# A change to a kernel

A Trainium2 kernel in Tile for eight cores. Each change is traced through the code before it is run; then its result is given, and at the end why.

## The inputs

From the reference program:

~~~python
D_MODEL = 1024
BATCH = 1
SEQ = 1024
DEPTH = 1
CTX_LEN = 256
GRID_W = 64
ATTN_HEADS = 4
ATTN_HEAD_DIM = 64
ATTN_V_DIM = 2 * ATTN_HEAD_DIM
ATTN_QK_W = ATTN_HEADS * 2 * ATTN_HEAD_DIM
ATTN_V_W = ATTN_HEADS * ATTN_V_DIM
CONV_W = 512
CONV_K = 3
MIX_W = ATTN_V_W + CONV_W
PROJ_W = 2 * ATTN_QK_W + ATTN_V_W + 3 * CONV_W
Q_BLOCK = 128
ROPE_BASE = 10000.0
ROT_AXIS = ATTN_HEAD_DIM // 2
N_EXPERTS = 16
CAP_FACTOR = 2
D_EXPERT = 1024
EPS = 1e-6
kernel_name = "hybrid_diffattn_shortconv_ecmoe_dit"
_drawn_inputs = setup_float32
def setup_float32(seed: int = 0) -> dict:
    key = jax.random.key(0)
    ks = jax.random.split(key, 24)
    f32 = jnp.float32
    nrm = lambda k, shape, s: jax.random.normal(k, shape, f32) * s
    gain = lambda k: 1.0 + 0.05 * jax.random.normal(k, (DEPTH, D_MODEL), f32)
    return {
        "x": nrm(ks[0], (BATCH, SEQ, D_MODEL), 1.0),
        "c": nrm(ks[1], (BATCH, D_MODEL), 1.0),
        "ctx": nrm(ks[2], (BATCH, CTX_LEN, D_MODEL), 1.0),
        "c_ctx": nrm(ks[3], (D_MODEL,), 1.0),
        "w_ada": nrm(ks[4], (DEPTH, D_MODEL, 6 * D_MODEL), 0.5 * D_MODEL ** -0.5),
        "b_ada": nrm(ks[5], (DEPTH, 6 * D_MODEL), 0.01),
        "norm_pre_mix": gain(ks[6]),
        "norm_post_mix": gain(ks[7]),
        "norm_pre_ffn": gain(ks[8]),
        "norm_post_ffn": gain(ks[9]),
        "w_in": nrm(ks[10], (DEPTH, D_MODEL, PROJ_W), D_MODEL ** -0.5),
        "conv_w": nrm(ks[11], (DEPTH, CONV_K, CONV_W), CONV_K ** -0.5),
        "lambda_q1": nrm(ks[12], (DEPTH, ATTN_HEAD_DIM), 0.1),
        "lambda_k1": nrm(ks[13], (DEPTH, ATTN_HEAD_DIM), 0.1),
        "lambda_q2": nrm(ks[14], (DEPTH, ATTN_HEAD_DIM), 0.1),
        "lambda_k2": nrm(ks[15], (DEPTH, ATTN_HEAD_DIM), 0.1),
        "subln_g": 1.0 + 0.05 * jax.random.normal(ks[16], (DEPTH, ATTN_V_DIM), f32),
        "w_out": nrm(ks[17], (DEPTH, MIX_W, D_MODEL), MIX_W ** -0.5),
        "w_router": nrm(ks[18], (DEPTH, D_MODEL, N_EXPERTS), D_MODEL ** -0.5),
        "w_gate": nrm(ks[19], (DEPTH, N_EXPERTS, D_MODEL, D_EXPERT), D_MODEL ** -0.5),
        "w_up": nrm(ks[20], (DEPTH, N_EXPERTS, D_MODEL, D_EXPERT), D_MODEL ** -0.5),
        "w_down": nrm(ks[21], (DEPTH, N_EXPERTS, D_EXPERT, D_MODEL), D_EXPERT ** -0.5),
    }
def setup_float32(seed=0):
    import zlib
    import numpy as np
    out = dict(_drawn_inputs(seed))
    spreads = {}
    factors = {'norm_post_ffn': 3.813,
     'lambda_q1': 2.726,
     'lambda_q2': 8.0,
     'lambda_k2': 3.059,
     'subln_g': 3.413}
    for name, (base, spread) in spreads.items():
        noise = np.random.default_rng([zlib.crc32(name.encode()), seed]).standard_normal(out[name].shape)
        drawn = base * np.exp(spread * noise) if base else spread * noise
        out[name] = __import__('jax').numpy.asarray(drawn.astype(out[name].dtype))
    for name, factor in factors.items():
        out[name] = (out[name] * factor).astype(out[name].dtype)
    return out
def setup_inputs():
    return {k: jnp.asarray(v).astype(jnp.bfloat16) for k, v in setup_float32(0).items()}
~~~

## The kernel

This version passes the check below. Parts that the changes do not touch are left out, as marked.

~~~python
import math
import numpy as np
from concourse.libnrt import PhysicalAddress
from concourse.replica_groups import get_dma_mask_from_physical, logical_to_physical_core_id
from concourse import mybir, bass
dt = mybir.dt
AX = mybir.AxisListType.X
ALU = mybir.AluOpType
AF = mybir.ActivationFunctionType
BF, FH, F32 = dt.bfloat16, dt.float16, dt.float32
M8 = ("core_a", "core_b", "hbm")
M4 = ("core_a", "core_b")
EPS = 1e-6
def input_shard_spec():
    return {
        "w_gate": (None, M8, None, None),
        "w_up": (None, M8, None, None),
        "w_down": (None, M8, None, None),
        "w_ada": (None, None, M8),
        "b_ada": (None, M8),
        "conv_w": (None, None, M4),
    }
def _consts():
    p = np.arange(128)
    ident = np.eye(128)
    R = np.zeros((128, 128))
# ... lines 27 to 33 left out
    iota = np.tile(np.arange(128) - 1000.0, (128, 1))
# ... lines 35 to 38 left out
    c16 = np.concatenate([ident, R, tri, ones, iota, mask, np.tile(np.array([0.0, 1.0, 1.0, 0.0]), (128, 1))], 1).astype(np.float16)
    rows = 16
    row = np.repeat(np.arange(rows), 64).astype(np.float64)
    col = np.tile(np.arange(64), rows).astype(np.float64)
# ... lines 43 to 48 left out
    E = np.zeros((48, 16, 128))
# ... lines 50 to 53 left out
def kernel(tc, ins, outs):
    nc = tc.nc
    out = outs[0]
    G = [list(range(8))]
    V, S, P, T, D = nc.vector, nc.scalar, nc.gpsimd, nc.tensor, nc.sync
# ... lines 59 to 62 left out
    def after(late, early):
        tc.add_manual_dep(late.ins, early.ins.name, mybir.DependencyInfo(mybir.DependencyClass.Sync, mybir.DependencyReason.DATA),
                          reason="issue order")
# ... lines 66 to 68 left out
    with tc.sbuf_pool(name="sb", bufs=1) as sb, tc.sbuf_pool(name="wk", bufs=2) as wk, \
            tc.psum_pool(name="pa", bufs=2) as pa, tc.psum_pool(name="pb", bufs=2) as pb, \
            tc.psum_pool(name="pc", bufs=2) as pc:
        def A(name):
            return pa.tile([128, 1024], F32, name=name, tag="a")
        def B(name):
            return pb.tile([128, 512], F32, name=name, tag="b")
        def C(name):
            return pc.tile([128, 512], F32, name=name, tag="c")
        vec = sb.tile([32, 128], BF, name="vec")
        V.memset(vec[:], 0.0)
        s2t = sb.tile([128, 8192], BF, name="s2t", tag="s2")
        wada = s2t[:, 0:6144].rearrange("p (k n) -> p k n", k=8)
        xcT = s2t[:, 6144:8192].rearrange("p (k n) -> p k n", k=8)
        c16 = sb.tile([128, 648], FH, name="c16")
        S.preload_act_table_set("silu_and_others")
        S.dma_start(out=vec[0:8, :], in_=ins["c"][0, :].rearrange("(k p) -> k p", p=128))
        S.dma_start(out=vec[8:16, :], in_=ins["c_ctx"][:].rearrange("(k p) -> k p", p=128))
        S.dma_start(out=vec[16:22, :], in_=ins["b_ada"][0, :].rearrange("(k p) -> k p", p=128))
        S.dma_start(out=vec[22:30, :], in_=ins["norm_pre_mix"][0, :].rearrange("(k p) -> k p", p=128))
        D.dma_start(out=c16[:, 0:128], in_=c16_d[:, 0:128])
# ... lines 90 to 92 left out
        xown = sb.tile([128, 1024], BF, name="xown")
        D.dma_start(out=xown[:], in_=ins["x"][0, bass.ds(pid * 128, 128), :])
        for k in range(4, 8, 2):
            D.dma_start(out=wada[:, k:k + 2], in_=wsrc[:, k:k + 2])
        vecb = sb.tile([32, 128], BF, name="vecb")
        P.memset(vecb[:], 0.0)
        def load_vecb():
            D.dma_start(out=vecb[0:8, :], in_=ins["norm_pre_ffn"][0, :].rearrange("(k p) -> k p", p=128))
            D.dma_start(out=vecb[8:9, :], in_=ins["subln_g"][:, :])
            D.dma_start(out=vecb[9:17, :], in_=ins["norm_post_mix"][0, :].rearrange("(k p) -> k p", p=128))
            D.dma_start(out=vecb[17:25, :], in_=ins["norm_post_ffn"][0, :].rearrange("(k p) -> k p", p=128))
            D.dma_start(out=vecb[25:28, :], in_=ins["conv_w"][0, :, :])
        lam4 = sb.tile([128, 4, 64], BF, name="lam4")
        xn = sb.tile([128, 10, 1024], BF, name="xn", tag="s1")
        wraw = sb.tile([128, 8, 6, 128], BF, name="wraw", tag="s3")
        wi = ins["w_in"][0].rearrange("(k p) (s n) -> p k s n", p=128, n=512)
        def load_x(i):
            return D.dma_start(out=xn[:, i:i + 2], in_=ins["x"][0, i * 128:(i + 2) * 128, :].rearrange("(i p) d -> p i d", p=128))
        def load_w(s):
            return D.dma_start(out=wraw[:, :, s, :], in_=wi[:, :, s, bass.ds(h * 128, 128)])
# ... lines 113 to 117 left out
        cs = sb.tile([128, 2, 1088], FH, name="cs", tag="cmp")
        D.dma_start(out=cs[:, :, 0:1024], in_=cs_d[:, :, :])
        load_w(0)
        D.dma_start(out=c16[:, 128:256], in_=c16_d[:, 128:256])
        D.dma_start(out=xn[:, 8:10], in_=ins["ctx"][0].rearrange("(i p) d -> p i d", p=128))
# ... lines 123 to 129 left out
        e48 = sb.tile([48, 256], FH, name="e48")
        D.dma_start(out=e48[:], in_=e48_d[:, bass.ds(pid * 256, 256)])
        wr = sb.tile([128, 8, 16], BF, name="wr")
        D.dma_start(out=wr[:], in_=ins["w_router"][0].rearrange("(k p) e -> p k e", p=128))
        wo = sb.tile([128, 8, 1024], BF, name="wo", tag="s7")
# ... lines 135 to 138 left out
        def load_experts(group, gate=None):
            for nm, e, k0, k1 in group:
                if (nm, e) not in wts:
                    lst, tag = {"w_gate": (wg, (None, "s3")), "w_up": (wu, (None, "s4")), "w_down": (wd, ("s2", "s5"))}[nm]
                    wts[nm, e] = sb.tile([128, 8, 1024], BF, name=f"{nm}{e}", tag=tag[e] or f"{nm}{e}")
# ... lines 144 to 153 left out
        ones_t = sb.tile([128, 128], FH, name="ones_t")
# ... lines 155 to 157 left out
        identb = sb.tile([128, 128], BF, name="identb")
        V.tensor_copy(identb[:], ident)
        epst = sb.tile([128, 1], F32, name="epst")
        V.memset(epst[:], EPS)
        onesb = sb.tile([128, 1], BF, name="onesb")
        P.memset(onesb[:], 1.0)
        def rms_rstd(dst, ms, w=1):
            m = sb.tile([128, w], F32, name=f"ms{nc_[0]}")
            nc_[0] += 1
            S.activation(m[:], ms, AF.Ln, bias=epst[:])
            return S.activation(dst, m[:], AF.Exp, scale=-0.5)
        nc_ = [0]
        def warm(n, rhs=None):
            pw = A("pw")
            for i in range(n):
                i_ = T.matmul(pw[:, 0:512], lhsT=identb[:], rhs=xn[:, 0, 0:512] if rhs is None else rhs, start=True, stop=True)
            return i_
# ... lines 175 to 177 left out
        csil = sb.tile([128, 2, 8], FH, name="csil")
# ... lines 179 to 183 left out
        cols = sb.tile([128, 64], F32, name="cols")
# ... lines 185 to 193 left out
        pay = sb.tile([128, 14], F32, name="pay")
        V.memset(pay[:, 13:14], 0.0)
        junk = sb.tile([128, 1024], BF, name="junk")
        S.activation(junk[:], xown[:], AF.Square, scale=1 / 32, accum_out=pay[:, 12:13])
        V.tensor_tensor(pay[:, 0:12].rearrange("p (j v) -> p j v", v=2), pm[:, 0:12].rearrange("p (j v) -> p j v", v=2),
                        cols[:, 16:22].unsqueeze(2).broadcast_to([128, 6, 2]), op=ALU.add)
        modr = sb.tile([128, 8, 14], F32, name="modr")
        with tc.collective(replica_groups=G, shared_outs=[modr[:]], sems=1) as cc:
            inc = cc.remote_dma_broadcast_einops(modr[:], pay[:], remote_sem=cc.sems[0], repeat="R p f -> S p R f")
            cc.wait_inc(cc.sems[0], inc, acquire=[modr[:]])
        xT = sb.tile([128, 8, 1092], BF, name="xT", tag="s4")
        P.memset(xT[:, :, 0:1], 0.0)
        P.memset(xT[:, :, 1025:1092], 0.0)
        xps = {}
        def xpose(i):
            pt = B(f"xt{i}") if i % 2 == 0 or i > 7 else C(f"xt{i}")
            xps[i] = pt[:].bitcast(BF).rearrange("p (k t) -> p k t", k=8)
            for k in range(8):
                T.transpose(xps[i][:, k, :], xn[:, i, k * 128:(k + 1) * 128], identb[:])
        def xevac(i):
            dst = xT[:, :, 1 + i * 128:1 + (i + 1) * 128] if i < 8 else xcT[:, :, (i - 8) * 128:(i - 7) * 128]
            if i % 2 == 0:
                V.tensor_copy(dst, xps[i])
            else:
                S.copy(dst, xps[i])
        s5t = sb.tile([128, 8192], FH, name="s5t", tag="s5")
        wp = s5t[:, 0:6144].rearrange("p (s k n) -> p s k n", k=8, s=6)
        wc = s5t[:, 6144:8192].rearrange("p (s k n) -> p s k n", k=8, s=2)
        wr2 = wraw[:].rearrange("p k s n -> p s k n")
        def scale_pool(dst, src, v, halves=2):
            for a_ in range(halves):
                n_ = dst.shape[1] // halves
                ks = slice(a_ * n_, (a_ + 1) * n_)
                i_ = P.tensor_tensor(dst[:, ks], src[:, ks], s1[:, ks, v:v + 1].broadcast_to([128, n_, 128]), op=ALU.mult)
                if pscale:
                    after(i_, pscale[-1])
                pscale.append(i_)
        def scale_w1(s, v=0, E=V):
            for k in range(8):
                dst = wp[:, s, k] if v == 0 else wc[:, s - 1, k]
                if E is S:
                    i_ = S.activation(dst, wr2[:, s, k], AF.Copy, scale=s1[:, k, v:v + 1])
                    if i_q:
                        after(i_, i_q[0])
# ... lines 238 to 244 left out
        bias = sb.tile([128, 12], F32, name="bias")
        def bias_cols(secs):
            pbias = B("pbias")
            for s in secs:
                for k in range(8):
                    T.matmul(pbias[:, 2 * s:2 * s + 2], lhsT=wr2[:, s, k], rhs=shv[:, k, :],
                             start=s == secs[0] and k == 0, stop=k == 7, skip_group_check=True)
            lo, hi = 2 * min(secs), 2 * max(secs) + 2
            def done():
                V.tensor_copy(bias[:, lo:hi], pbias[:, lo:hi])
            return done
        def view(t_, off, w):
            return t_[:, bass.ds(off, 1024)].rearrange("p (c t) -> p c t", t=128)[:, :, 0:w]
        P0 = par * 64
        mod = sb.tile([128, 8, 12], F32, name="mod")
        mv = mod[:].rearrange("p r (j v) -> p (r j) v", v=2)
        ss = sb.tile([128, 10], F32, name="ss")
        rstd = sb.tile([128, 10], F32, name="rstd")
        s1 = sb.tile([128, 8, 2], F32, name="s1v")
        shv = sb.tile([128, 8, 2], FH, name="shv")
        shb = sb.tile([128, 2, 128], FH, name="shb", tag="OT")
        drstd = sb.tile([128, 10, 128], FH, name="drstd", tag="ds2")
        rsb = sb.tile([128, 1348], FH, name="rsb", tag="hte0")
        csr = sb.tile([128, 2, 1088], FH, name="csr", tag="csr")
# ... lines 269 to 272 left out
        kT = [sb.tile([128, 1280], FH, name="kA", tag="kt"), sb.tile([128, 1280], FH, name="kB", tag="yb")]
        qT = [sb.tile([128, 512], FH, name="qA"), sb.tile([128, 512], FH, name="qB")]
        for m in range(2):
            P.memset(kT[m][64 - m * 64:128 - m * 64, :], -64.0)
        ab = sb.tile([128, 2, 1024], FH, name="ab", tag="t4y")
        abq = sb.tile([128, 2, 8, 64], FH, name="abq", tag="abq")
        btk = sb.tile([128, 2, 1024], FH, name="btk", tag="t4h")
        btq = sb.tile([128, 2, 8, 64], FH, name="btq", tag="sl0")
        def angles(hf):
            sl = slice(hf * 512, (hf + 1) * 512)
            for a_ in range(2):
                V.tensor_tensor(ab[:, a_, sl], pks[hf][:, 0:512], csr[:, a_, sl], op=ALU.mult)
        pks = []
        def proj_k(hf):
            pks.append(A("pk"))
            for k in range(8):
                T.matmul(pks[hf][:, 0:512], lhsT=wp[:, 1, k], rhs=xT[:, k, 1 + hf * 512:1 + (hf + 1) * 512],
                         start=k == 0, stop=k == 7)
        def rotate(dst, bt, ab_):
            pr = C("pr")
            for n_, (l_, r_) in enumerate(((ident, bt[0]), (Rm, bt[1]), (ident, ab_[0]), (Rm, ab_[1]))):
                T.matmul(pr[:], lhsT=l_, rhs=r_, start=n_ == 0, stop=n_ == 3)
            for m in range(2):
                i_ = S.copy(dst[m], pr[m * 64:m * 64 + 64, :])
            return i_
        ET = mybir.EngineType
        with tc.manual_schedule(engines={ET.PE, ET.Activation, ET.DVE}):
            xpose(0)
            xpose(1)
# ... lines 302 to 305 left out
            V.scalar_tensor_tensor(s1[:], mv[:, 8:16, :], 1.0, cols[:, 22:30].unsqueeze(2).broadcast_to([128, 8, 2]),
                                   op0=ALU.add, op1=ALU.mult)
            V.tensor_copy(shv[:], mv[:, 0:8, :])
            scale_w1(1)
# ... lines 310 to 319 left out
            for hf in range(2):
                T.matmul(px[:, hf * 512:(hf + 1) * 512], lhsT=ones,
                         rhs=drstd[:, hf * 4:(hf + 1) * 4].rearrange("p i t -> p (i t)"), start=True, stop=True)
            S.copy(rsb[:, 1:1025], px[:])
            xpose(5)
            xevac(4)
# ... lines 326 to 342 left out
            for i in range(2):
                S.activation(junk[:], xn[:, 8 + i], AF.Square, scale=1 / 32, accum_out=ss[:, 8 + i:9 + i])
            rms_rstd(rstd[:, 8:10], ss[:, 8:10], 2)
            scale_w1(1, 1, S)
# ... lines 347 to 372 left out
        sh2 = sb.tile([128, 8], F32, name="sh2v")
        P.tensor_copy(sh2[:], mv[:, 24:32, 0])
        PT = sb.tile([128, 2, 5, 1024], FH, name="PT", tag="s1")
        mxp = [sb.tile([128, 128], BF, name=f"mxp{qh}") for qh in range(2)]
        mx3 = [sb.tile([128, 4, 3], F32, name=f"mx3{qh}") for qh in range(2)]
        for t_ in mxp:
            P.memset(t_[:], 0.0)
        def rowmax(qh, pi, ql):
            n0, n1 = ((0, 512), (512, 1024), (1024, 1280))[pi]
            qt = qh * 2 + ql
            ps = A("ps1")
            for m in range(2):
                r0 = m * 64
                i_ = T.matmul(ps[:, m * 512:m * 512 + n1 - n0], lhsT=qT[m][r0:r0 + 64, qt * 128:(qt + 1) * 128], rhs=kT[m][r0:r0 + 64, n0:n1],
                         start=True, stop=True)
            V.reduce_max(mx3[qh][:, ql:4:2, pi], ps[:].rearrange("p (m x) -> p m x", m=2)[:, :, 0:n1 - n0], axis=AX)
            return i_
        def maxcols(qh):
            for m in range(2):
                V.reduce_max(mxp[qh][:, 64 - m * 64 + 2 * qh:64 - m * 64 + 2 * qh + 2], mx3[qh][:, 2 * m:2 * m + 2, :], axis=AX)
        def maxrows(qh):
            pmt = B("pmt")
            pmtb = pmt[:].bitcast(BF)[:, 0:128]
            T.transpose(pmtb, mxp[qh][:], identb[:])
            for m in range(2):
                hs = slice(64 - m * 64, 128 - m * 64)
                V.tensor_tensor(qT[m][hs, qh * 256:(qh + 1) * 256].rearrange("p (a b) -> p a b", a=2),
                                pmtb[hs, :].unsqueeze(1).broadcast_to([64, 2, 128]),
                                mask[hs, 2 * qh:2 * qh + 2].unsqueeze(2).broadcast_to([64, 2, 128]), op=ALU.mult)
        pos_, o1s, so, ro = {}, {}, {}, {}
        def scores(qh, kp):
            st = A("st")
            for k2 in range(2):
                kt = kp * 2 + k2
                for m in range(2):
                    T.matmul(st[:, m * 512 + k2 * 256:m * 512 + (k2 + 1) * 256], lhsT=kT[m][:, kt * 128:(kt + 1) * 128],
                             rhs=qT[m][:, qh * 256:(qh + 1) * 256], start=True, stop=True)
            S.activation(PT[:, qh, kp], st[:], AF.Exp, scale=0.125)
        def values(qh, kp):
            if kp == 0:
                pos_[qh] = [C("po"), C("po")]
            for k2 in range(2):
                kt = kp * 2 + k2
                for ql in range(2):
                    for m in range(2):
                        off = m * 512 + k2 * 256 + ql * 128
                        T.matmul(pos_[qh][ql][:, m * 256:m * 256 + 129], lhsT=PT[:, qh, kp, off:off + 128], rhs=vv[:, vidx[kt], 0:129],
                                 start=kt == 0 and m == 0, stop=kt == 9, skip_group_check=True)
        def combine_maps(qh):
            so[qh] = sb.tile([128, 2], F32, name=f"so{qh}")
            ro[qh] = sb.tile([128, 2], F32, name=f"ro{qh}")
            o1s[qh] = []
            rcs = [sb.tile([128, 2], F32, name=f"rc{qh}{ql}") for ql in range(2)]
            o0s = []
            for ql in range(2):
                p_ = pos_[qh][ql]
                V.reciprocal(rcs[ql][:], p_[:].rearrange("p (m f) -> p m f", m=2)[:, :, 128])
                o0 = wk.tile([128, 128], F32, name="o0", tag="o0")
                o0s.append(o0)
                if qh == 1:
                    S.activation(o0[:], p_[:, 0:128], AF.Copy, scale=rcs[ql][:, 0:1])
                else:
                    V.tensor_scalar(o0[:], p_[:, 0:128], rcs[ql][:, 0:1], None, op0=ALU.mult)
            for ql in range(2):
                V.tensor_scalar(rcs[ql][:, 1:2], rcs[ql][:, 1:2], nlam[:], None, op0=ALU.mult)
            for ql in range(2):
                o1 = sb.tile([128, 128], F32, name=f"o1{qh}{ql}", tag=f"o1t{ql}")
                V.scalar_tensor_tensor(o1[:], pos_[qh][ql][:, 256:384], rcs[ql][:, 1:2], o0s[ql][:], op0=ALU.mult, op1=ALU.add)
                o1s[qh].append(o1)
        def subln_a(qh):
            for ql in range(2):
                S.activation(junk[:, 0:128], o1s[qh][ql][:], AF.Square, scale=128 ** -0.5, accum_out=so[qh][:, ql:ql + 1])
            rms_rstd(ro[qh][:], so[qh][:], 2)
        def subln_b(qh):
            ons = []
            for ql in range(2):
                on = wk.tile([128, 128], FH, name="on", tag="on")
                V.tensor_scalar(on[:], o1s[qh][ql][:], ro[qh][:, ql:ql + 1], None, op0=ALU.mult)
                ons.append(on)
            pot = B("pot")
            poth = pot[:].bitcast(FH)[:, 0:256]
            for ql in range(2):
                tail_pe.append(T.transpose(poth[:, ql * 128:(ql + 1) * 128], ons[ql][:], ident))
            V.tensor_scalar(snd[:, 4 * qh:4 * qh + 4, 0, :], poth.rearrange("p (c t) -> p c t", t=64), sg[:], None, op0=ALU.mult)
        tail_pe = []
        bvb = sb.tile([128, 2, 128], FH, name="bvb", tag="wk2")
        vsrc = sb.tile([128, 5, 130], FH, name="vsrc", tag="snd")
        snd = sb.tile([128, 8, 2, 64], FH, name="snd", tag="snd")
        P.memset(vsrc[:, :, 128:130], 1.0)
        rown = sb.tile([128, 5], F32, name="rown")
        P.tensor_copy(rown[:, 0:4], rstd[:, bass.ds(par * 4, 4)])
        P.tensor_copy(rown[:, 4:5], rstd[:, bass.ds(par + 8, 1)])
        vall = sb.tile([128, 8, 650], FH, name="vall", tag="w_up0")
        vv = sb.tile([128, 10, 130], FH, name="vv", tag="sl1")
        vidx = [0, 1, 2, 3, 5, 6, 7, 8, 4, 9]
        def value_bias():
            pbv = C("pbv")
            T.matmul(pbv[:, 0:256], lhsT=ones, rhs=shb[:].rearrange("p a b -> p (a b)"), start=True, stop=True)
            S.copy(bvb[:].rearrange("p a b -> p (a b)"), pbv[:, 0:256])
        def value_rows(i):
            pvv = C("pvv")
            for k in range(8):
                if i < 4:
                    T.matmul(pvv[:, 0:128], lhsT=xT[:, k, bass.ds(par * 512 + 1 + i * 128, 128)], rhs=wp[:, 2, k], start=k == 0, stop=k == 7)
                else:
                    T.matmul(pvv[:, 0:128], lhsT=xcT[:, k, bass.ds(par * 128, 128)], rhs=wc[:, 1, k], start=k == 0, stop=k == 7)
            S.activation(vsrc[:, i, 0:128], pvv[:, 0:128], AF.Copy, scale=rown[:, i:i + 1])
            if i:
                i_add.append(add_bias(i))
        def add_bias(i):
            return P.tensor_tensor(vsrc[:, i, 0:128], vsrc[:, i, 0:128], bvb[:, 0 if i < 4 else 1], op=ALU.add)
        def value_exchange():
            with tc.collective(replica_groups=G, shared_outs=[vall[:]], sems=1) as cc:
                inc = cc.remote_dma_broadcast_einops(vall[:], vsrc[:].rearrange("p a b -> p (a b)"), remote_sem=cc.sems[0],
                                                     repeat="R p f -> S p R f")
                cc.wait_inc(cc.sems[0], inc, acquire=[vall[:]])
        gx = sb.tile([128, 4, 8, 66], FH, name="gx", tag="t4h")
        gcn, xcn, gbn, uu = gx[:, 0], gx[:, 1], gx[:, 2, :, 0:64], gx[:, 3]
        def conv_gx(s, dstt, hf):
            pg = B("pg")
            pg3 = pg[:, 0:264].rearrange("p (c t) -> p c t", t=66)
            dst = dstt[:, hf * 4:hf * 4 + 4]
            for k in range(8):
                T.matmul(pg3, lhsT=wp[:, s, k], rhs=view(xT[:, k], P0, 66)[:, hf * 4:hf * 4 + 4, :], start=k == 0, stop=k == 7)
            S.copy(dst, pg3)
            i_ = P.tensor_tensor(dst, dst, view(rsb, P0, 66)[:, hf * 4:hf * 4 + 4], op=ALU.mult)
            after(i_, i_pool[-1])
            i_pool.append(i_)
        def conv_gb(k0, k1):
            if k0 == 0:
                pgb_.append(B("pgb"))
            pgb3 = pgb_[0][:].rearrange("p (c t) -> p c t", t=64)
            for k in range(k0, k1):
                T.matmul(pgb3, lhsT=wp[:, 3, k], rhs=view(xT[:, k], P0 + 1, 64), start=k == 0, stop=k == 7, skip_group_check=True)
        pgb_ = []
        def conv_gbn():
            pgb3 = pgb_[0][:].rearrange("p (c t) -> p c t", t=64)
            V.tensor_tensor(gbn, pgb3, view(rsb, P0 + 1, 64), op=ALU.mult)
        yy = sb.tile([128, 2, 8, 64], F32, name="yy", tag="t4y")
        def conv_uu():
            V.tensor_scalar(xcn, xcn, bias[:, 10:11], None, op0=ALU.add)
            V.scalar_tensor_tensor(uu, gcn, bias[:, 8:9], xcn, op0=ALU.add, op1=ALU.mult)
            P.tensor_tensor(uu[:, 0, 0:1], uu[:, 0, 0:1], c16[:, bass.ds(644 + par * 2, 1)], op=ALU.mult)
            i_uu = P.tensor_tensor(uu[:, 7, 65:66], uu[:, 7, 65:66], c16[:, bass.ds(645 + par * 2, 1)], op=ALU.mult)
            i_pool.append(i_uu)
        def conv_taps():
            y0, y1 = yy[:, 0], yy[:, 1]
            V.tensor_scalar(y0, uu[:, :, 0:64], cols[:, 55:56], None, op0=ALU.mult)
            V.scalar_tensor_tensor(y1, uu[:, :, 1:65], cols[:, 56:57], y0, op0=ALU.mult, op1=ALU.add)
            V.scalar_tensor_tensor(y0, uu[:, :, 2:66], cols[:, 57:58], y1, op0=ALU.mult, op1=ALU.add)
        def conv_out():
            V.scalar_tensor_tensor(snd[:, :, 1, :], gbn, bias[:, 6:7], yy[:, 0], op0=ALU.add, op1=ALU.mult)
        gcol = sb.tile([128, 2, 8], F32, name="gcol")
        s2 = sb.tile([128, 8], F32, name="s2v")
        wrs = sb.tile([128, 8, 16], F32, name="wrs")
        wgs = sb.tile([128, 8, 16], F32, name="wgs", tag="wk1")
        pbe_ = sb.tile([128, 16], F32, name="pbe_")
        w3 = sb.tile([128, 2, 8, 3, 16], BF, name="w3", tag="hte1")
        be3 = sb.tile([128, 3, 16], BF, name="be3")
        W2all = sb.tile([128, 8, 48], BF, name="W2all")
        W2p = sb.tile([128, 48], BF, name="W2p")
        xw = sb.tile([128, 16], F32, name="xw")
        be = sb.tile([128, 16], F32, name="be")
        onesbb = sb.tile([128, 128], BF, name="onesbb")
        P.memset(onesbb[:], 1.0)
        def split3(E, dst, src, tag):
            r_ = sb.tile(list(src.shape), F32, name="r_", tag=tag)
            E.tensor_copy(dst[0], src)
            E.tensor_tensor(r_[:], src, dst[0], op=ALU.subtract)
            E.tensor_copy(dst[1], r_[:])
            return E.tensor_tensor(dst[2], r_[:], dst[1], op=ALU.subtract)
        def fold_t():
            pwt = B("pwt")
            pwtb = pwt[:].bitcast(BF).rearrange("p (k t) -> p k t", k=8)
            wsl = wo[:, bass.ds(pid, 1), :].rearrange("p a f -> p (a f)")
            for k in range(8):
                T.transpose(pwtb[:, k, :], wsl[:, k * 128:(k + 1) * 128], identb[:])
            V.tensor_copy(woT[:], pwtb)
        def fold_w():
            pw2 = B("pw2")
            for k in range(8):
                T.matmul(pw2[:, 0:48], lhsT=woT[:, k], rhs=w3[:, 0, k].rearrange("p s e -> p (s e)"), start=k == 0, stop=k == 7)
            w2 = sb.tile([128, 16], F32, name="w2")
            V.tensor_reduce(w2[:], pw2[:, 0:48].rearrange("p (s e) -> p e s", s=3), axis=AX, op=ALU.add)
            split3(V, [W2p[:, j * 16:(j + 1) * 16] for j in range(3)], w2[:], "w2r")
            with tc.collective(replica_groups=G, shared_outs=[W2all[:]], sems=1) as cc:
                inc = cc.remote_dma_broadcast_einops(W2all[:], W2p[:], remote_sem=cc.sems[0], repeat="R p f -> S p R f")
                cc.wait_inc(cc.sems[0], inc, acquire=[W2all[:]])
        def fold_x():
            pxw = B("pxw")
            for k in range(8):
                T.matmul(pxw[:, 0:48], lhsT=xT[:, k, bass.ds(pid * 128 + 1, 128)], rhs=w3[:, 1, k].rearrange("p s e -> p (s e)"),
                         start=k == 0, stop=k == 7)
            V.tensor_reduce(xw[:], pxw[:, 0:48].rearrange("p (s e) -> p e s", s=3), axis=AX, op=ALU.add)
        def fold_be():
            pbe = B("pbe")
            T.matmul(pbe[:, 0:48], lhsT=onesbb[:], rhs=be3[:].rearrange("p s e -> p (s e)"), start=True, stop=True)
            V.tensor_reduce(be[:], pbe[:, 0:48].rearrange("p (s e) -> p e s", s=3), axis=AX, op=ALU.add)
        def scale_act(s, k0, k1):
            for k in range(k0, k1):
                S.activation(wp[:, s, k], wr2[:, s, k], AF.Copy, scale=s1[:, k, 0:1])
        lam_init = 0.8 - 0.6 * math.exp(-0.3 * 0)
        dgs, i_gate, i_add, i_pool = [], [], [], []
        def make_dg(g):
            dg = sb.tile([128, 8, 128], FH, name="dg", tag=("ds1", "ds2")[g])
            dgs.append(dg)
            i_ = P.tensor_tensor(dg[:], ident.unsqueeze(1).broadcast_to([128, 8, 128]), gcol[:, g, :].unsqueeze(2).broadcast_to([128, 8, 128]),
                            op=ALU.mult)
            after(i_, i_pool[-1])
        with tc.manual_schedule(engines={ET.PE, ET.Activation, ET.DVE}):
# ... lines 583 to 589 left out
            T.matmul(pxc[:, 0:256], lhsT=ones, rhs=drstd[:, 8:10].rearrange("p i t -> p (i t)"), start=True, stop=True)
            S.copy(cols[:, 30:58], pvbb[:, 0:28])
            xevac(9)
            S.copy(rsb[:, 1092:1348], pxc[:, 0:256])
            value_rows(0)
            rowmax(0, 1, 0)
            V.scalar_tensor_tensor(s2[:], mv[:, 32:40, 0], 1.0, cols[:, 30:38], op0=ALU.add, op1=ALU.mult)
            pkc = C("pkc")
            for k in range(8):
                T.matmul(pkc[:, 0:256], lhsT=wc[:, 0, k], rhs=xcT[:, k, :], start=k == 0, stop=k == 7)
            kc_ = sb.tile([128, 256], FH, name="kc", tag="abq")
# ... lines 601 to 636 left out
            wbe = sb.tile([128, 8, 16], F32, name="wbe", tag="wk2")
# ... lines 638 to 641 left out
            maxcols(1)
            S.copy(vv[:, 0:5].rearrange("p b f -> p (b f)"), vall[:, bass.ds(h * 2, 1)].rearrange("p a f -> p (a f)"))
            maxrows(1)
            scores(0, 1)
            V.tensor_copy(vv[:, 5:10].rearrange("p b f -> p (b f)"), vall[:, bass.ds(h * 2 + 1, 1)].rearrange("p a f -> p (a f)"))
            bias_cols((3, 4, 5))()
            lp = sb.tile([128, 2, 64], F32, name="lp", tag="abq")
            V.tensor_tensor(lp[:], lam4[:, 0::2, :], lam4[:, 1::2, :], op=ALU.mult)
            ls = sb.tile([128, 2], F32, name="ls")
            V.reduce_sum(ls[:], lp[:], axis=AX)
            woT = sb.tile([128, 8, 128], BF, name="woT", tag="csr")
            fold_t()
            values(0, 0)
            scores(0, 2)
            le = sb.tile([128, 2], F32, name="le")
# ... lines 657 to 661 left out
            nlam = sb.tile([128, 1], F32, name="nlam")
            V.scalar_tensor_tensor(nlam[:], le[:, 1:2], -lam_init, le[:, 0:1], op0=ALU.add, op1=ALU.subtract)
            sg = sb.tile([128, 1], F32, name="sg")
            V.tensor_scalar(sg[:], cols[:, 38:39], 1.0 - lam_init, None, op0=ALU.mult)
            V.tensor_reduce(pbe_[:], wbe[:].rearrange("p k e -> p e k"), axis=AX, op=ALU.add)
            split3(V, [be3[:, j] for j in range(3)], pbe_[:], "ber")
            values(0, 2)
# ... lines 669 to 700 left out
        rec = sb.tile([128, 2, 8, 64], FH, name="rec", tag="sl0")
        with tc.collective(replica_groups=G, shared_outs=[rec[:]], sems=1) as cc:
            inc = cc.remote_dma_broadcast_einops(rec[:], snd[:], remote_sem=cc.sems[0], rearrange="R p S a f -> S p a R f")
            cc.wait_inc(cc.sems[0], inc, acquire=[rec[:]])
        G12 = sb.tile([128, 2, 1024], FH, name="G12")
        G1, G2 = G12[:, 0], G12[:, 1]
        for g in range(2):
            dg = dgs[g]
            pgx = A("pgx")
            for hf in range(2):
                i_ = T.matmul(pgx[:, hf * 512:(hf + 1) * 512], lhsT=ones, rhs=dg[:, hf * 4:(hf + 1) * 4].rearrange("p a b -> p (a b)"),
                              start=True, stop=True)
                after(i_, tail_pe[-1])
            S.copy(G12[:, g], pgx[:])
        warm(2, wo[:, 0, 0:512])
        pW = B("pW")
        pmx = [C("pmx"), C("pmx"), B("pmx")]
        sm2 = sb.tile([128, 3], F32, name="sm2")
        gm = sb.tile([128, 1024], F32, name="gm", tag="t4y")
        hh_ = sb.tile([128, 1024], F32, name="hh", tag="t4h")
        hb = sb.tile([128, 1024], BF, name="hb", tag="kt")
        hall = sb.tile([128, 8, 1024], BF, name="hall", tag="s1")
        ssh2 = sb.tile([128, 3], F32, name="ssh2")
        junk2 = sb.tile([128, 256], F32, name="junk2", tag="csr")
        pay2 = sb.tile([128, 84], F32, name="pay2")
        P.memset(pay2[:], 0.0)
        halves = [slice(0, 512), slice(512, 1024)]
        pieces = [slice(0, 512), slice(512, 768), slice(768, 1024)]
        for hf, sl in enumerate(pieces):
            n_ = sl.stop - sl.start
            for j in range(8):
                a_, hh = divmod(j, 4)
                lhs = rec[:, a_, 2 * hh:2 * hh + 2, :].rearrange("p r t -> p (r t)")
                i_ = T.matmul(pmx[hf][:, 0:n_], lhsT=lhs, rhs=wo[:, j, sl], start=j == 0, stop=j == 7)
                if hf == 0 and j == 0:
                    load_experts([("w_gate", 1, 2, 8), ("w_up", 1, 0, 2)], i_)
                if hf == 0:
                    T.matmul(pW[:, 0:48], lhsT=lhs, rhs=W2all[:, j], start=j == 0, stop=j == 7)
            S.activation(junk[:, 0:n_], pmx[hf][:, 0:n_], AF.Square, scale=1 / 32, accum_out=sm2[:, hf:hf + 1])
            if hf < 2:
                V.tensor_tensor(gm[:, sl], pmx[hf][:, 0:n_], G1[:, sl], op=ALU.mult)
        sm = sb.tile([128, 1], F32, name="sm")
        i_sm = V.reduce_sum(sm[:], sm2[:], axis=AX)
        rm = sb.tile([128, 1], F32, name="rm")
        rms_rstd(rm[:], sm[:])
        after(V.tensor_tensor(gm[:, 768:1024], pmx[2][:, 0:256], G1[:, 768:1024], op=ALU.mult), i_sm)
        mixw = sb.tile([128, 16], F32, name="mixw")
        V.tensor_reduce(mixw[:], pW[:, 0:48].rearrange("p (s e) -> p e s", s=3), axis=AX, op=ALU.add)
        for hf, sl in enumerate(pieces):
            if hf == 2:
                P.tensor_tensor(gm[:, sl], gm[:, sl], rm[:].broadcast_to([128, 256]), op=ALU.mult)
                P.tensor_tensor(hh_[:, sl], gm[:, sl], xown[:, sl], op=ALU.add)
            else:
                V.scalar_tensor_tensor(hh_[:, sl], gm[:, sl], rm[:], xown[:, sl], op0=ALU.mult, op1=ALU.add)
            if hf == 1:
                V.tensor_tensor_reduce(junk2[:], hh_[:, sl], hh_[:, sl], 1 / 1024, 0.0, ALU.mult, ALU.add, ssh2[:, 1:2])
            else:
                i_ = S.activation(junk[:, sl], hh_[:, sl], AF.Square, scale=1 / 32, accum_out=ssh2[:, hf:hf + 1])
                if hf == 2:
                    after(i_, i_sq)
                i_sq = i_
        def send_h(hf, gate=None):
            sl = halves[hf]
            i_ = P.tensor_copy(hb[:, sl], hh_[:, sl])
            if gate is not None:
                after(i_, gate)
            with tc.collective(replica_groups=G, shared_outs=[hall[:, :, sl]], sems=1) as cc:
                inc = cc.remote_dma_broadcast_einops(hall[:, :, sl], hb[:, sl], remote_sem=cc.sems[0], repeat="R p f -> S p R f")
                cc.wait_inc(cc.sems[0], inc, acquire=[hall[:, :, sl]])
        send_h(0)
        lt = sb.tile([128, 16], F32, name="lt")
        V.scalar_tensor_tensor(lt[:], mixw[:], rm[:], xw[:], op0=ALU.mult, op1=ALU.add)
        sh_ = sb.tile([128, 1], F32, name="ssh")
        V.reduce_sum(sh_[:], ssh2[:], axis=AX)
        rms_rstd(pay2[:, 16:17], sh_[:])
        lg = sb.tile([128, 16], F32, name="lg")
        i_lg = V.scalar_tensor_tensor(lg[:], lt[:], pay2[:, 16:17], be[:], op0=ALU.mult, op1=ALU.add)
        nm = sb.tile([128, 1], F32, name="nm")
        V.tensor_reduce(nm[:], lg[:], axis=AX, op=ALU.max, negate=True)
        ex = sb.tile([128, 16], F32, name="ex")
        es = sb.tile([128, 1], F32, name="es")
        i_ex = S.activation(ex[:], lg[:], AF.Exp, bias=nm[:], accum_out=es[:])
        after(S.preload_act_table_set("silu_and_others"), i_ex)
        V.reciprocal(es[:], es[:])
        b3 = sb.tile([128, 3, 16], BF, name="b3")
        r1 = sb.tile([128, 16], F32, name="r1")
# ... lines 787 to 792 left out
        def busy(n, gate=None):
            for _ in range(n):
                i_ = T.matmul(pwr[:, 0:512], lhsT=identb[:], rhs=xown[:, 0:512], start=True, stop=True)
                if gate is not None:
                    after(i_, gate)
# ... lines 798 to 803 left out
        affr = sb.tile([128, 8, 84], F32, name="affr", tag="snd")
        with tc.collective(replica_groups=G, shared_outs=[affr[:]], sems=1) as cc:
            inc = cc.remote_dma_broadcast_einops(affr[:], pay2[:], remote_sem=cc.sems[0], repeat="R p f -> S p R f")
            cc.wait_inc(cc.sems[0], inc, acquire=[affr[:]])
        send_h(1, i_pay)
        affT = sb.tile([48, 8, 128], BF, name="affT")
        i_aff = V.tensor_copy(affT[:], affr[0:48, :, 20:84].bitcast(BF))
        load_experts([("w_up", 1, 2, 8), ("w_down", 1, 0, 8)], i_aff)
        a2 = sb.tile([128, 2, 8], F32, name="a2")
        V.tensor_copy(a2[:], affr[:, :, bass.ds(pid * 2, 2)].rearrange("p r e -> p e r"))
        na2 = sb.tile([128, 2, 8], F32, name="na2")
        V.tensor_scalar(na2[:], a2[:], -1.0, None, op0=ALU.mult)
        rs2 = sb.tile([128, 8], F32, name="rs2")
        V.tensor_copy(rs2[:], affr[:, :, 16])
        zz = sb.tile([128, 8], F32, name="zz")
        V.memset(zz[:], 1.0)
        mo = sb.tile([128, 2, 2048], BF, name="mo", tag="s7")
        OHr = mo[:, 0].rearrange("p (e i s) -> p e i s", i=8, e=2)
        OHg = mo[:, 1].rearrange("p (e i s) -> p e i s", i=8, e=2)
        xs0 = sb.tile([128, 2, 4, 128], BF, name="xs0", tag="abq")
        xs1 = sb.tile([128, 2, 4, 128], BF, name="xs1", tag="csr")
        xsT = lambda e, k: (xs0 if k < 4 else xs1)[:, e, k % 4]
        OT = sb.tile([128, 2, 1024], BF, name="OT", tag="OT")
        yb = sb.tile([128, 2, 1024], BF, name="yb", tag="yb")
        NB = 5
        OTall, yall = [], []
        poss = []
        def rank(e):
# ... lines 832 to 839 left out
            cnt = sb.tile([128, 8], F32, name=f"cnt{e}")
            nb = NB if e == 0 else 0
            if e == 0:
                arow = sb.tile([128, NB * 128], F32, name="arow", tag="ds2")
                S.copy(arow[:], par_[:, 0:NB * 128])
            for i in range(nb, 8):
                i_ = S.activation(junk[:], par_[:], AF.Sign, bias=na2[:, e, i:i + 1], accum_out=cnt[:, i:i + 1])
                if e == 1 and i > 2:
                    after(i_, i_xs[-1])
            sel = sb.tile([128, 8], FH, name=f"sel{e}")
            if e == 0:
                prk = B("prk")
                for i in range(8):
                    cmp_ = wk.tile([128, NB * 128], BF, name="cmp_", tag="cmp_")
                    i_ = V.tensor_scalar(cmp_[:], arow[:], a2[:, e, i:i + 1], None, op0=ALU.is_lt)
                    for b_ in range(NB):
                        T.matmul(prk[:, b_:b_ + 1], lhsT=cmp_[:, b_ * 128:(b_ + 1) * 128], rhs=onesb[:],
                                 start=i == 0 and b_ == 0, stop=i == 7, skip_group_check=True)
                    busy(1, i_)
                V.tensor_scalar(sel[:, 0:nb], prk[:, 0:nb], 127.5, None, op0=ALU.is_lt)
            return lambda: slots(e, nb, sel, cnt)
        def slots(e, nb, sel, cnt):
            V.tensor_scalar(sel[:, nb:8], cnt[:, nb:8], -768.0, None, op0=ALU.is_lt)
            inc_ = sb.tile([128, 9], FH, name=f"incp{e}")
            P.memset(inc_[:], 0.0)
            V.tensor_tensor_scan(inc_[:, 1:9], zz[:], sel[:], 0.0, op0=ALU.mult, op1=ALU.add)
            ppos = B("ppos")
            T.matmul(ppos[:, 0:8], lhsT=tri, rhs=sel[:], start=True, stop=False)
            i_pp.append(T.matmul(ppos[:, 0:8], lhsT=ones, rhs=inc_[:, 0:8], start=False, stop=True))
            pos = sb.tile([128, 8], F32, name=f"pos{e}")
            V.scalar_tensor_tensor(pos[:], sel[:], -1000.0, ppos[:, 0:8], op0=ALU.mult, op1=ALU.add)
            poss.append(pos)
            for i in range(8):
                V.tensor_scalar(OHr[:, e, i], iota, pos[:, i:i + 1], rs2[:, i:i + 1], op0=ALU.is_equal, op1=ALU.mult)
        def gather(e):
            pxs = [C("pxs"), C("pxs")]
            for i, k in [(i, k0 + k) for k0 in (0, 4) for i in range(8) for k in range(4)]:
                    i_ = T.matmul(pxs[k // 4][:, (k % 4) * 128:(k % 4 + 1) * 128], lhsT=hall[:, i, k * 128:(k + 1) * 128], rhs=OHr[:, e, i],
                             start=i == 0 and k % 4 == 0, stop=i == 7, skip_group_check=True)
            i_gx.append(i_)
            for k in range(4):
                V.tensor_scalar(xs0[:, e, k], pxs[0][:, k * 128:(k + 1) * 128], s2[:, k:k + 1], sh2[:, k:k + 1], op0=ALU.mult, op1=ALU.add)
                i_ = S.activation(xs1[:, e, k], pxs[1][:, k * 128:(k + 1) * 128], AF.Identity, scale=s2[:, 4 + k:5 + k], bias=sh2[:, 4 + k:5 + k])
            i_xs.append(i_)
        i_xs, i_gx, i_pp = [], [], []
        def weigh(e):
            for i in range(8):
                V.tensor_scalar(OHg[:, e, i], iota, poss[e][:, i:i + 1], a2[:, e, i:i + 1], op0=ALU.is_equal, op1=ALU.mult)
        def share(e):
            po_ = B("poT")
            pob = po_[:].bitcast(BF)
            for i in range(8):
                T.transpose(pob[:, i * 128:(i + 1) * 128], OHg[:, e, i], identb[:])
            V.tensor_copy(OT[:, e], pob)
            o_ = sb.tile([128, 8, 1024], BF, name=f"OTall{e}", tag=("w_gate0", "s1")[e])
            OTall.append(o_)
            with tc.collective(replica_groups=G, shared_outs=[o_[:]], sems=1) as cc:
                inc = cc.remote_dma_broadcast_einops(o_[:], OT[:, e], remote_sem=cc.sems[0], repeat="R p f -> S p R f")
                cc.wait_inc(cc.sems[0], inc, acquire=[o_[:]])
        def ffn(e, mid=None):
            hTe = sb.tile([128, 8, 128], BF, name="hTe", tag=f"hte{e}")
            for fq in range(2):
                pgt = B("pgt")
                put = C("put")
                for kh in range(2):
                    for w_, p_ in ((wg, pgt), (wu, put)):
                        for f4 in range(4):
                            f = fq * 4 + f4
                            for k in range(kh * 4, kh * 4 + 4):
                                i_ = T.matmul(p_[:, f4 * 128:(f4 + 1) * 128], lhsT=w_[e][:, k, f * 128:(f + 1) * 128], rhs=xsT(e, k),
                                              start=f4 == 0 and k == 0, stop=k == 7, skip_group_check=True)
                                if fq == 0 and f4 == 0 and k == 0:
                                    after(i_, i_gx[e])
                sl_ = sb.tile([128, 512], F32, name="sl", tag=("sl0", "sl1")[fq])
                last_silu.append(S.activation(sl_[:], pgt[:], AF.Silu))
                V.tensor_tensor(hTe[:, fq * 4:(fq + 1) * 4].rearrange("p a b -> p (a b)"), sl_[:], put[:], op=ALU.mult)
            if mid is not None:
                mid()
            for hf in range(2):
                py = A("py")
                for f in range(8):
                    i_ = T.matmul(py[:, 0:512], lhsT=hTe[:, f], rhs=wd[e][:, f, hf * 512:(hf + 1) * 512],
                                  start=f == 0, stop=f == 7)
                if hf == 0:
                    V.tensor_copy(yb[:, e, 0:512], py[:, 0:512])
                else:
                    V.tensor_copy(yb[:, e, 512:768], py[:, 0:256])
                    V.tensor_copy(yb[:, e, 768:1024], py[:, 256:512])
            last_down.append(i_)
            y_ = sb.tile([128, 8, 128], BF, name=f"yall{e}", tag=("t4y", "snd")[e])
            yall.append(y_)
            with tc.collective(replica_groups=G, shared_outs=[y_[:]], sems=1) as cc:
                inc = cc.remote_dma_broadcast_einops(y_[:], yb[:, e].rearrange("p (s f) -> p s f", s=8), remote_sem=cc.sems[0],
                                                     rearrange="R p S f -> S p R f")
                cc.wait_inc(cc.sems[0], inc, acquire=[y_[:]])
        last_silu, last_down = [], []
        rank(0)()
        gather(0)
        slots1 = rank(1)
        weigh(0)
        ffn(0, lambda: (share(0), slots1()))
        weigh(1)
        share(1)
        gather(1)
        ffn(1)
        after(S.preload_act_table_set("natural_log_exp_and_others"), last_silu[-1])
        pf = [A("pf"), C("pf1"), C("pf2")]
        cuts = ((0, 4), (4, 7), (7, 8))
        fs = sb.tile([128, 8, 128], BF, name="fs", tag="kt")
        for e in range(2):
            for p_, (lo, hi) in zip(pf, cuts):
                for r in range(8):
                    for i in range(lo, hi):
                        i_ = T.matmul(p_[:, (i - lo) * 128:(i - lo + 1) * 128], lhsT=OTall[e][:, r, i * 128:(i + 1) * 128], rhs=yall[e][:, r],
                                      start=e == 0 and r == 0 and i == lo, stop=e == 1 and r == 7, skip_group_check=True)
                        if e == 0 and r == 0 and i == lo:
                            after(i_, last_down[-1])
                if e == 1:
                    S.copy(fs[:, lo:hi].rearrange("p a b -> p (a b)"), p_[:, 0:(hi - lo) * 128])
        ff = sb.tile([128, 1024], BF, name="ff", tag="ds1")
        with tc.collective(replica_groups=G, shared_outs=[ff[:]], sems=1) as cc:
            inc = cc.remote_dma_broadcast_einops(ff[:].rearrange("p (r f) -> p r f", r=8), fs[:], remote_sem=cc.sems[0],
                                                 rearrange="R p S f -> S p R f")
            cc.wait_inc(cc.sems[0], inc, acquire=[ff[:]])
        sf = sb.tile([128, 1], F32, name="sf")
        S.activation(junk[:], ff[:], AF.Square, scale=1 / 32, accum_out=sf[:])
        rf = sb.tile([128, 1], F32, name="rf")
        rms_rstd(rf[:], sf[:])
        ht2 = sb.tile([128, 1024], F32, name="ht2", tag="t4y")
        ob = sb.tile([128, 1024], BF, name="ob", tag="ds2")
        for sl in halves:
            V.tensor_tensor(ht2[:, sl], ff[:, sl], G2[:, sl], op=ALU.mult)
        for sl in [slice(q_ * 256, (q_ + 1) * 256) for q_ in range(4)]:
            V.scalar_tensor_tensor(ob[:, sl], ht2[:, sl], rf[:], hh_[:, sl], op0=ALU.mult, op1=ALU.add)
        D.dma_start(out=out[0, 0:128, :], in_=ob[:])
        oall = sb.tile([128, 7168], BF, name="oall", tag="s7")
        ocut = (0, 256, 512, 768, 1024)
        oal = [oall[:, 7 * a_:7 * b_].rearrange("p (r f) -> p r f", r=7) for a_, b_ in zip(ocut, ocut[1:])]
        for q_ in range(4):
            P.memset(oall[:, q_ * 1792:(q_ + 1) * 1792].bitcast(F32), 0.0)
        with tc.collective(replica_groups=G, shared_outs=[oall[:]], sems=4) as cc:
            for arm in tc.SwitchCoreId([mybir.EngineType.Pool]):
                rank_ = arm.logical % 8
                base = arm.logical - rank_
                phys = [logical_to_physical_core_id(base + r, arm.node_id_4, trn_type="TRN2") for r in range(8)]
                if rank_ == 0:
                    total = sum(bin(get_dma_mask_from_physical(phys[r], phys[0])).count("1") for r in range(1, 8))
                    cc.wait_entry_barrier(synchronizes=[oall[:]])
                    for hf in range(4):
                        cc.wait_inc(cc.sems[hf], total, acquire=[oal[hf]])
                else:
                    pa = PhysicalAddress.from_phys(phys[0], node_id=arm.node_id_4)
                    for hf in range(4):
                        cc.remote_dma(oal[hf][:, rank_ - 1], ob[:, ocut[hf]:ocut[hf + 1]], remote_sem=cc.sems[hf], pid=pa.pnc,
                                      routing_id=pa.rid, dma_engine_mask=get_dma_mask_from_physical(phys[rank_], phys[0]))
        for hf in range(4):
            sl = slice(ocut[hf], ocut[hf + 1])
            D.dma_start(out=out[0, 128:1024, sl].rearrange("(r p) f -> p r f", p=128), in_=oal[hf])
~~~

## The check

Each version is built for the chip and then run in the instruction-level simulator with its race detector on. The run must end, and the outputs must be finite and agree with the reference within bounds. A version can fail by a data race, a semaphore race, a deadlock, NaN or inf, wrong values, a read of memory that it has not written, or a refusal by the build. The simulator fills memory that was never written with NaN and refuses most reads of bytes that still belong to an earlier tile. Tile gives a tile its slot at its first write; tiles of one tag take their slots in the order in which the code first writes them, while other ready work may be reordered; a deadlock over slots is found when the kernel is built.

## Change 1, to the kernel above

~~~diff
--- before.py
+++ after.py
@@ -943,9 +943,11 @@
         gather(1)
         ffn(1)
         after(S.preload_act_table_set("natural_log_exp_and_others"), last_silu[-1])
-        pf = [A("pf"), C("pf1"), C("pf2")]
-        cuts = ((0, 4), (4, 7), (7, 8))
-        fs = sb.tile([128, 8, 128], BF, name="fs", tag="kt")
+        pf = [A("pf"), C("pf1"), C("pf2"), B("pf3")]
+        cuts = ((0, 4), (4, 6), (6, 7), (7, 8))
+        junk3 = sb.tile([128, 128], F32, name="junk3", tag="hte0")
+        fs4 = sb.tile([128, 8, 65], F32, name="fs4", tag="kt")
+        fs = fs4[:].bitcast(BF)
         for e in range(2):
             for p_, (lo, hi) in zip(pf, cuts):
                 for r in range(8):
@@ -955,23 +957,29 @@
                         if e == 0 and r == 0 and i == lo:
                             after(i_, last_down[-1])
                 if e == 1:
-                    S.copy(fs[:, lo:hi].rearrange("p a b -> p (a b)"), p_[:, 0:(hi - lo) * 128])
-        ff = sb.tile([128, 1024], BF, name="ff", tag="ds1")
-        with tc.collective(replica_groups=G, shared_outs=[ff[:]], sems=1) as cc:
-            inc = cc.remote_dma_broadcast_einops(ff[:].rearrange("p (r f) -> p r f", r=8), fs[:], remote_sem=cc.sems[0],
+                    S.copy(fs[:, lo:hi, 0:128], p_[:, 0:(hi - lo) * 128].rearrange("p (a b) -> p a b", b=128))
+                    for i in range(lo, hi):
+                        V.tensor_tensor_reduce(junk3[:], fs[:, i, 0:128], fs[:, i, 0:128], 1 / 1024, 0.0, ALU.mult, ALU.add,
+                                               fs4[:, i, 64:65])
+        ff4 = sb.tile([128, 8, 65], F32, name="ff4", tag="ds1")
+        ff = ff4[:].bitcast(BF)
+        with tc.collective(replica_groups=G, shared_outs=[ff4[:]], sems=1) as cc:
+            inc = cc.remote_dma_broadcast_einops(ff4[:], fs4[:], remote_sem=cc.sems[0],
                                                  rearrange="R p S f -> S p R f")
-            cc.wait_inc(cc.sems[0], inc, acquire=[ff[:]])
+            cc.wait_inc(cc.sems[0], inc, acquire=[ff4[:]])
         sf = sb.tile([128, 1], F32, name="sf")
-        S.activation(junk[:], ff[:], AF.Square, scale=1 / 32, accum_out=sf[:])
+        V.reduce_sum(sf[:], ff4[:, :, 64], axis=AX)
         rf = sb.tile([128, 1], F32, name="rf")
         rms_rstd(rf[:], sf[:])
         ht2 = sb.tile([128, 1024], F32, name="ht2", tag="t4y")
         ob = sb.tile([128, 1024], BF, name="ob", tag="ds2")
-        for sl in halves:
-            V.tensor_tensor(ht2[:, sl], ff[:, sl], G2[:, sl], op=ALU.mult)
+        for E, sl in zip((V, P), halves):
+            E.tensor_tensor(ht2[:, sl].rearrange("p (r f) -> p r f", f=128), ff[:, sl.start // 128:sl.stop // 128, 0:128],
+                            G2[:, sl].rearrange("p (r f) -> p r f", f=128), op=ALU.mult)
         for sl in [slice(q_ * 256, (q_ + 1) * 256) for q_ in range(4)]:
             V.scalar_tensor_tensor(ob[:, sl], ht2[:, sl], rf[:], hh_[:, sl], op0=ALU.mult, op1=ALU.add)
-        D.dma_start(out=out[0, 0:128, :], in_=ob[:])
+        for sl in halves:
+            D.dma_start(out=out[0, 0:128, sl], in_=ob[:, sl])
         oall = sb.tile([128, 7168], BF, name="oall", tag="s7")
         ocut = (0, 256, 512, 768, 1024)
         oal = [oall[:, 7 * a_:7 * b_].rearrange("p (r f) -> p r f", r=7) for a_, b_ in zip(ocut, ocut[1:])]
~~~

### Trace

1. Hunks in order.
 - `pf` gains `B("pf3")` (pool `pb`, tag b). `cuts` becomes `((0, 4), (4, 6), (6, 7), (7, 8))`.
 - New `junk3` [128,128] F32, tag `hte0`. `fs` becomes a BF view of `fs4` [128,8,65] F32, tag `kt`.
 - `S.copy` writes `fs[:, lo:hi, 0:128]`. New `V.tensor_tensor_reduce` calls write `junk3` and `fs4[:, i, 64:65]`.
 - `ff4` [128,8,65] F32 replaces `ff` under tag `ds1`; the collective moves F32 rows of 65.
 - `sf` comes from `V.reduce_sum(sf[:], ff4[:, :, 64], axis=AX)`; the Square into `junk` goes.
 - The `ht2` halves are split between V and P through 3-D views. The store of `ob` splits in two.

2. PSUM budget. `pa` holds two tiles of 4096 bytes, four banks; `pb` and `pc` hold two banks each, eight in all. `pf3` is another tile of tag b, so no bank is added. Does it find a slot? The tag b tiles last written before it are the two `pgt` of `ffn(1)`, each read by its Silu, and their results feed `hTe` and then the down matmuls. The first matmul of each piece carries `after(i_, last_down[-1])`, so both `pgt` have been read by then. `pf1` and `pf2` take the two tag c slots after both `put` are read by the `hTe` multiply. No tile that is needed later holds a slot that these four wait for, so there is no cycle.

3. Accumulation by hand. First trip e=0, piece (0,4), r=0: i=0 has `start` true, and i=1,2,3 write columns 128..511 of the same bank without it. The Trainium skill's PSUM page says the first clears the bits of the whole bank and leaves the others to overwrite, so they start clean. Piece (4,6) uses columns 0..255 of `pf1`; (6,7) columns 0..127 of `pf2`; (7,8) columns 0..127 of `pf3`, i=7, `start` at i==lo. Each piece is a distinct bank, so no start clears another's partial sum. e=1, r=7 is the last trip with `stop`. The cuts cover 0..7 once; `zip` pairs four with four.

4. Layout of `fs4`. A row is 65 floats, 260 bytes; the BF view has 130 elements per row, shape [128,8,130]. Elements 0..127 are bytes 0..255, and float 64 is bytes 256..259, elements 128 and 129. Does the copy overlap the statistic? `fs[:, lo:hi, 0:128]` stops at byte 255, so they are disjoint. Source and destination of the copy: for (4,6), [128,2,128] from 256 columns; for (7,8), [128,1,128] from 128. Shapes agree. ScalarE reads PSUM as F32 and writes SBUF, which is legal. The bitcast of a 3-D F32 view has a model in `affr[0:48, :, 20:84].bitcast(BF)`.

5. Is every byte of `fs4` written before the collective sends it? The i loop over `range(lo, hi)` runs 0..3, 4..5, 6, 7, all at e==1, so float 64 of every row is written, and the copies cover floats 0..63. The send reads `fs4[:]` whole, under the same tile, so Tile orders it after ScalarE and VectorE both. No hole is left.

6. The reduction instruction. `V.tensor_tensor_reduce(junk3[:], fs[:, i, 0:128], fs[:, i, 0:128], 1 / 1024, 0.0, ALU.mult, ALU.add, fs4[:, i, 64:65])` has the argument order of the earlier one into `ssh2[:, 1:2]`. There it is added to Square terms scaled by (1/32)^2, so the scale gives x²/1024. Inputs are BF, output and accumulator F32, so the sum is not low precision. Both inputs start at partition 0, so the quadrant hang condition of the Trainium skill's VectorE page does not arise. It reads what ScalarE wrote, a tracked dependency between engines. Eight calls rewrite `junk3`, which nobody reads; the writes are in one tile on one engine.

7. Slots of the tags. `kt`: `kA` is 1280×2 = 2560 bytes and `fs4` 8×260 = 2080; it fits. The previous holder `hb` is the source of the `send_h` collectives; does `fs4` wait for them? Its release depends on all accessors, the remote sends included. `hte0`: `rsb` 2696 bytes, `junk3` 512; `hTe` of e=0 is last read by the down matmuls of `ffn(0)`. `ds1`: `dg` is 2048, `ff4` 2080, so at most 32 bytes (plus padding) of growth; the total cannot be formed from the printed lines.

8. Meaning of the exchange. `pf` on core R gives, for token tile i, 128 tokens by feature chunk R, since `yall` received chunk S of each `yb`. The pattern `R p S f -> S p R f` sends row S of core R to row R of core S. So core S gets `ff4[p, R, 0:64]` as chunk R of its own token p, and `ff4[p, R, 64]` as that chunk's mean-square share. Summing over eight rows gives the sum of squares over 1024 features divided by 1024, what the removed Square gave on the same BF values. `ff4[:, :, 64]` is [128,8] with step 65, reduced to [128,1].

9. Could the F32 transport corrupt BF pairs? Source and destination are both F32, so no cast is asked for. A pair reads as a NaN only if its high BF is non-finite, which finite values are not.

10. Collective sync. `shared_outs`, the destination and `acquire` all name `ff4[:]`, one semaphore, `inc` as returned; `ff` is only a view of the same tile. The later readers are V's `reduce_sum`, V's half 0 and P's half 1, all after the acquire. `ff4` takes the place of `dg`, whose matmuls precede `G12`, as `shared_outs` requires of the slot.

11. The split multiply. Half 0: `ff[:, 0:4, 0:128]`, half 1: `ff[:, 4:8, 0:128]`, each [128,4,128] against `G2` viewed as [128,4,128] and `ht2` likewise. P touches only SBUF, so the bar on GpSimd and PSUM is not met. The two write disjoint halves of `ht2`, tag `t4y`, whose earlier tile `yall0` was read by e=0 matmuls; both writers go into the tile after that release. Does `ob` wait for P? Slices 2 and 3 read `ht2[:, 512:1024]`, a tracked read. Could Pool sit in the last collective before its multiply? The send reads `ob`, which depends on that multiply, so the multiply must precede it.

12. Neighbours and remains. The removed Square leaves no reader of `junk`; the Ln and Exp in `rms_rstd` still follow the preload. `D.dma_start(out=out[0, 0:128, sl], in_=ob[:, sl])` writes disjoint column halves, each after two `ob` slices; rows 128..1023 are separate.

13. No fault was met. The riskiest new access is the send of `fs4[:]` with the sum in float 64, closed by `for i in range(lo, hi)` with cuts covering 0..7. The residual doubt is the size of `ds1` and builder checks out of sight. The forecast is that the version passes.

Verdict before the run: it passes the check (chance of passing: 88 in 100).

### Result

The version passed the check.

## Why change 1 passed

A near version deadlocked:

~~~text
concourse.bass_interp.DeadlockException: Deadlock detected!
Tile oall_2095 (needed by I-2096, InstMemset from kernel.py::984) is waiting for a slot of tag 's7' of pool 'sb' (bufs=1); all of that tag's slots are held by mo_1273.
Tile OTall0_1618 (needed by I-1619, InstRemoteDMABroadcastHostgenTriggerAnt from kernel.py::896) is waiting for a slot of tag 'w_gate0' of pool 'sb' (bufs=1); all of that tag's slots are held by w_gate0_1099.
Tile xs1_1275 (needed by I-1441, InstActivation from kernel.py::882) is waiting for a slot of tag 'csr' of pool 'sb' (bufs=1); all of that tag's slots are held by junk2_1143.
[cut]
~~~

From that version to this one:

~~~diff
--- before.py
+++ after.py
@@ -946,5 +946,7 @@
         pf = [A("pf"), C("pf1"), C("pf2"), B("pf3")]
         cuts = ((0, 4), (4, 6), (6, 7), (7, 8))
-        fs = sb.tile([128, 8, 130], BF, name="fs", tag="kt")
+        junk3 = sb.tile([128, 128], F32, name="junk3", tag="hte0")
+        fs4 = sb.tile([128, 8, 65], F32, name="fs4", tag="kt")
+        fs = fs4[:].bitcast(BF)
         for e in range(2):
             for p_, (lo, hi) in zip(pf, cuts):
@@ -958,13 +960,14 @@
                     S.copy(fs[:, lo:hi, 0:128], p_[:, 0:(hi - lo) * 128].rearrange("p (a b) -> p a b", b=128))
                     for i in range(lo, hi):
-                        V.tensor_tensor_reduce(junk2[:, 0:128], fs[:, i, 0:128], fs[:, i, 0:128], 1 / 1024, 0.0, ALU.mult, ALU.add,
-                                               fs[:, i, 128:130].bitcast(F32))
-        ff = sb.tile([128, 8, 130], BF, name="ff", tag="ds1")
-        with tc.collective(replica_groups=G, shared_outs=[ff[:]], sems=1) as cc:
-            inc = cc.remote_dma_broadcast_einops(ff[:], fs[:], remote_sem=cc.sems[0],
+                        V.tensor_tensor_reduce(junk3[:], fs[:, i, 0:128], fs[:, i, 0:128], 1 / 1024, 0.0, ALU.mult, ALU.add,
+                                               fs4[:, i, 64:65])
+        ff4 = sb.tile([128, 8, 65], F32, name="ff4", tag="ds1")
+        ff = ff4[:].bitcast(BF)
+        with tc.collective(replica_groups=G, shared_outs=[ff4[:]], sems=1) as cc:
+            inc = cc.remote_dma_broadcast_einops(ff4[:], fs4[:], remote_sem=cc.sems[0],
                                                  rearrange="R p S f -> S p R f")
-            cc.wait_inc(cc.sems[0], inc, acquire=[ff[:]])
+            cc.wait_inc(cc.sems[0], inc, acquire=[ff4[:]])
         sf = sb.tile([128, 1], F32, name="sf")
-        V.reduce_sum(sf[:], ff[:, :, 128:130].bitcast(F32).rearrange("p r o -> p (r o)"), axis=AX)
+        V.reduce_sum(sf[:], ff4[:, :, 64], axis=AX)
         rf = sb.tile([128, 1], F32, name="rf")
         rms_rstd(rf[:], sf[:])
~~~

The easiest place to break was the scratch output of the added reductions. `junk3 = sb.tile([128, 128], F32, name="junk3", tag="hte0")` keeps it right: its slot comes from `hTe` of `ffn(0)`, last read by that call's down matmuls, long before the `e == 1` copies.

The near version wrote `junk2[:, 0:128]` there instead. `junk2` holds tag `csr`, and the next tile of that tag is `xs1`, first written in `gather(0)`. A release depends on all accessors (the language rule), so `junk2` could be freed only after the late reductions. These need `fs`, hence `pf`, `yall`, `ffn` and `xs1`: a cycle. The message names the pair: `xs1_1275 (needed by I-1441, InstActivation ...)` waits for `csr`, held by `junk2_1143`.

The other two printed waits are likely downstream. `w_gate0_1099` stays held because the gate matmuls of `ffn(0)` read `xsT(e, k)`, which is `xs1` for `k >= 4`. `mo_1273` stays held because the transposes and gathers that read it cannot all finish.

The change from BF rows of 130 to F32 rows of 65 keeps 260 bytes per row; whether the BF form would have passed with its own scratch tile is not run.

On a chip. No chip run of this version is shown, and a pass in the simulator leaves that open.

The trace in hindsight. The forecast was right. Step 7 decided it: "`hTe` of e=0 is last read by the down matmuls of `ffn(0)`" frees `hte0` before `junk3`. Step 13 nevertheless ranked the send of `fs4[:]` as the riskiest access, while the near version broke at the scratch output of the reductions. Step 7 had stated the rule that decides this, "Its release depends on all accessors", but step 13 did not rank it.

Step 11's reason, "The send reads `ob`", is not false: it rests on the arms that send. The `rank_ == 0` arm has no send; it has `cc.wait_entry_barrier` and four `cc.wait_inc`, and each `cc.wait_inc` only declares a count and holds no engine.

The byte counts recount: 2560, 2080, 2696, 512 and 2048. The pass settles the `ds1` space and builder-check doubts. Step 7's `ds1` total rested on left-out lines.

To carry over. When a change adds a late write to a scratch tile in a tag with one slot, list the later tiles of that tag and check whether the new write depends on any of them; if so, the slot wait is a cycle.
